# A change to a kernel

A Trainium2 kernel in raw Bass. Each change is traced through the code before it is run; then its result is given, and at the end why.

## The inputs

From the reference program:

~~~python
D_MODEL = 1024
BATCH = 1
SEQ = 1024
DEPTH = 1
MIX_WIDTH = D_MODEL
ATTN_WIDTH = MIX_WIDTH // 2
RET_WIDTH = MIX_WIDTH - ATTN_WIDTH
HEAD_DIM = 64
N_Q_HEADS = ATTN_WIDTH // HEAD_DIM
N_KV_HEADS = 2
GQA_GROUP = N_Q_HEADS // N_KV_HEADS
WINDOW = 128
BLOCK = 128
RET_HEADS = 4
RET_DK = RET_WIDTH // RET_HEADS
RET_DV = RET_WIDTH // RET_HEADS
CHUNK = 128
D_FF = 4 * D_MODEL
EPS = 1e-6
NEG_INF = -1e30
IN_SPLITS = (ATTN_WIDTH, N_KV_HEADS * HEAD_DIM, N_KV_HEADS * HEAD_DIM, RET_HEADS * RET_DK, RET_HEADS * RET_DK, RET_HEADS * RET_DV, RET_WIDTH)
IN_WIDTH = ATTN_WIDTH + 2 * N_KV_HEADS * HEAD_DIM + 2 * RET_HEADS * RET_DK + RET_HEADS * RET_DV + RET_WIDTH
kernel_name = 'hybrid_swa_sink_retention_adaln_block'
_drawn_inputs = setup_inputs
def setup_inputs(seed: int = 0) -> dict:
    key = jax.random.key(seed)
    ks = jax.random.split(key, 14)
    f32 = jnp.float32
    def normal(k, shape, scale):
        return jax.random.normal(k, shape, f32) * scale
    return {
        'x': normal(ks[0], (BATCH, SEQ, D_MODEL), 1.0),
        'c': normal(ks[1], (BATCH, D_MODEL), 1.0),
        'norm1_g': 1.0 + normal(ks[2], (DEPTH, D_MODEL), 0.05),
        'norm2_g': 1.0 + normal(ks[3], (DEPTH, D_MODEL), 0.05),
        'w_ada': normal(ks[4], (DEPTH, D_MODEL, 6 * D_MODEL), 0.5 * D_MODEL ** -0.5),
        'b_ada': normal(ks[5], (DEPTH, 6 * D_MODEL), 0.02),
        'w_in': normal(ks[6], (DEPTH, D_MODEL, IN_WIDTH), D_MODEL ** -0.5),
        'q_norm_g': 1.0 + normal(ks[7], (DEPTH, HEAD_DIM), 0.05),
        'k_norm_g': 1.0 + normal(ks[8], (DEPTH, HEAD_DIM), 0.05),
        'sinks': normal(ks[9], (DEPTH, N_Q_HEADS), 0.5),
        'ret_norm_g': 1.0 + normal(ks[10], (DEPTH, RET_WIDTH), 0.05),
        'w_out': normal(ks[11], (DEPTH, MIX_WIDTH, D_MODEL), MIX_WIDTH ** -0.5),
        'w_mlp1': normal(ks[12], (DEPTH, D_MODEL, D_FF), D_MODEL ** -0.5),
        'w_mlp2': normal(ks[13], (DEPTH, D_FF, D_MODEL), D_FF ** -0.5),
    }
def setup_inputs(seed=0):
    import zlib
    import numpy as np
    out = dict(_drawn_inputs(seed))
    spreads = {}
    factors = {'norm1_g': 3.787,
     'q_norm_g': 8.0,
     'k_norm_g': 8.0,
     'sinks': 200.0,
     'ret_norm_g': 7.364,
     'norm2_g': 8.0}
    for name, (base, spread) in spreads.items():
        noise = np.random.default_rng([zlib.crc32(name.encode()), seed]).standard_normal(out[name].shape)
        drawn = base * np.exp(spread * noise) if base else spread * noise
        out[name] = __import__('jax').numpy.asarray(drawn.astype(out[name].dtype))
    for name, factor in factors.items():
        out[name] = (out[name] * factor).astype(out[name].dtype)
    return out
~~~

## The kernel

This version passes the check below. Parts that the changes do not touch are left out, as marked.

~~~python
from contextlib import ExitStack
import concourse.bass as bass
from concourse import mybir
F32 = mybir.dt.float32
F32R = mybir.dt.float32r
ALU = mybir.AluOpType
ACT = mybir.ActivationFunctionType
AX_X = mybir.AxisListType.X
P = 128
D = 1024
S = 1024
KT = D // P
NB = S // P
HALF = 512
# ... lines 15 to 23 left out
N_OUT = D // P
XS = 4
HK = KT // 2
PAIRS = 16
CHUNK_PAIRS = 4
CHUNKS = PAIRS // CHUNK_PAIRS
# ... lines 30 to 34 left out
B11, B21, T2, T1, T3, B22, NT4 = range(7)
A11, A12, S2, S1, S3, S4, A22 = range(7)
# ... lines 37 to 56 left out
UP_SUMS = [("e25", 0), ("c22", 0), ("c11", 1), ("c11", 0), ("c12", 0), ("e25", 1), ("c22", 1), ("c21", 0), ("c12", 1),
           ("c21", 1), ("c11", 2)]
SQUARES = [("b22", 0), ("b11", 0), ("b12", 0), ("b21", 0), ("b22", 1), ("b11", 1), ("b12", 1)]
for _p in range(2, PAIRS):
    _more = _p + 1 < PAIRS
    UP_COPIES += [("e1", _p + 1)] * _more + [("e5", _p), ("e2", _p)]
    UP_SUMS += [("c11", _p + 1)] * _more + [("e25", _p), ("c22", _p), ("c12", _p), ("c21", _p)]
    SQUARES += [("b21", _p - 1)] + [("b11", 2)] * (_p == 2) + [("b11", _p + 1)] * _more + [("b22", _p), ("b12", _p)]
SQUARES += [("b21", PAIRS - 1)]
def count(table, name, p):
# ... lines 67 to 73 stand in the diff
C_W = 1552
V_C, V_BADA, V_N1, V_N2, V_RET, V_QG, V_KG, V_ROWS = 0, 8, 56, 64, 72, 76, 77, 78
def shape_constants():
    import numpy as np
    c = np.zeros((P, C_W), np.float64)
# ... lines 79 to 92 left out
def hybrid_layer(nc, x, c, norm1_g, norm2_g, w_ada, b_ada, w_in, q_norm_g, k_norm_g, sinks,
                 ret_norm_g, w_out, w_mlp1, w_mlp2, consts, x_spill, out):
    ctx = ExitStack()
    with ctx:
        KB = 1024
        BASE = 16512
        ACTS, REG, WTS, TMPB, TMP = BASE, BASE + 64 * KB, BASE + 160 * KB, BASE + 184 * KB, BASE + 200 * KB
        def at(name, shape, off, dt=F32):
            return nc.alloc_sbuf_tensor_at(name, [P] + shape, dt, offset=off)
        act_hi = at("act_hi", [KT, S], ACTS, F32R)
        act_lo = at("act_lo", [KT, S], ACTS + 32 * KB, F32R)
        proj = at("proj", [N_PROJ, S], REG + 8 * KB)
        x1t = at("x1t", [KT, S], REG)
        CMB = {B11: (ACTS, ACTS + 8 * KB), B22: (ACTS + 16 * KB, ACTS + 24 * KB), B21: (ACTS + 32 * KB, ACTS + 40 * KB),
               T3: (ACTS + 48 * KB, ACTS + 56 * KB), T1: (REG + 32 * KB, REG + 40 * KB), T2: (REG + 48 * KB, REG + 64 * KB),
               NT4: (REG + 56 * KB, REG + 72 * KB)}
        cmb_hi = [at(f"cmb_hi{i}", [HK, HALF], CMB[i][0], F32R) for i in range(7)]
        cmb_lo = [at(f"cmb_lo{i}", [HK, HALF], CMB[i][1], F32R) for i in range(7)]
        cmb_f = [at(f"cmb_f{i}", [HK, HALF], CMB[i][1]) for i in range(7)]
        wm_hi = at("wm_hi", [7 * HK, P], REG + 80 * KB, F32R)
        wm_lo = at("wm_lo", [7 * HK, P], WTS + 8 * KB, F32R)
        wm_f = at("wm_f", [7 * HK, P], WTS + 8 * KB)
        RAW = [[[WTS + (4 * o + 2 * l) * KB for l in range(2)] for o in range(2)],
# ... lines 116 to 121 stand in the diff
        w_lo = at("w_lo", [2, KT, P], WTS + 16 * KB, F32R)
        cst = at("cst", [C_W], TMP)
        small = {}
        o = TMP + C_W * 4
        for name, *shape in (("vec", V_ROWS), ("ct", KT), ("ada", 6 * KT), ("a1", KT), ("a2", KT), ("qg8", 1), ("eps", 1),
# ... lines 127 to 191 left out
        def sem(name):
            return ctx.enter_context(nc.semaphore(name))
# ... lines 194 to 205 left out
        s_evp, s_eva, s_evb, s_rel = (sem(n) for n in ("proj_stored", "out_a_added", "out_b_added", "relu_done"))
# ... lines 207 to 232 left out
        s_h2, s_f2, s_act2 = sem("normed2"), sem("normed2_shifted"), sem("normed2_split")
        s_tf, s_th, s_tl = sem("normed2_sums"), sem("normed2_sums_hi"), sem("normed2_sums_split")
        s_rawm = [sem("mlp_raw_loaded_0"), sem("mlp_raw_loaded_1")]
        s_s, s_whm, s_wlm = sem("weight_sums"), sem("mlp_weights_hi"), sem("mlp_weights_split")
# ... lines 237 to 242 stand in the diff
        out_t = out[0].rearrange("(b p) n -> p b n", p=P)
        block = ctx.enter_context(nc.Block())
        def wait(eng, s, v):
            if not isinstance(v, int) or v > 0:
                eng.wait_ge(s, v)
        def wait_used(eng, t):
            if t >= T_A:
                eng.wait_ge(s_mma, 3 if t == T_A else 2 * min(t - T_A + 1, N_OUT))
            elif t >= 0:
                eng.wait_ge(s_mmp, t + 1)
        def n_loads(t):
            return 2 if TQ <= t < TQ + GQA or T_A <= t < T_B else 1
        def loaded(t):
# ... lines 256 to 262 stand in the diff
            return 4 * (w - 1) + 2 * (i == A12)
        def blocks_of(i):
            return slice(HK * i, HK * (i + 1))
        def hi_of(w, i):
# ... lines 267 to 269 left out
        def slot_free(eng, w, i):
            if is_early(w, i):
                eng.wait_ge(s_mmb, N_OUT + early_tile(w, i) + 2)
            elif w:
# ... lines 274 to 290 left out
        def n_c11(p):
            return count(UP_SUMS, "c11", p)
# ... lines 293 to 298 left out
        def n_c21(p):
            return count(UP_SUMS, "c21", p)
        def n_b11(p):
            return count(SQUARES, "b11", p)
        def n_b22(p):
            return count(SQUARES, "b22", p)
        def n_b12(p):
            return count(SQUARES, "b12", p)
# ... lines 307 to 314 stand in the diff
                ("Z", False, 0, 1), ("X", False, 1, 0))
        ACC1 = 0
        NU = NB * NKV
        T_ATT = TQ + GQA
# ... lines 319 to 321 left out
        OUT_A = [(0, 0), (1, 0), (0, 1), (1, 1)] + [(m, half) for m in range(2, N_OUT) for half in range(2)]
        NORM2_UNITS = {N_OUT + 1: 1, N_OUT + 2: 1, N_OUT + 3: 1, N_OUT + 4: 1, N_OUT + 5: 1, N_OUT + 6: 1, N_OUT + 7: 2}
        assert sum(NORM2_UNITS.values()) == KT
        EARLY_HI = {4: [(0, A11), (0, A12)], 5: [(0, S1)], 6: [(0, S2)], 7: [(0, S4)], 8: [(0, S3), (0, A22)],
# ... lines 326 to 330 left out
        def _(sp):
            sp.dma_start(vrow[V_C:V_C + KT, :], c.rearrange("b (t p) -> (b t) p", p=P)).then_inc(s_c, 16)
            sp.dma_start(cst[:, 0:C_BLK], consts[:, 0:C_BLK]).then_inc(s_id, 16)
            for n in range(NB):
                if n >= XS:
                    sp.wait_ge(s_xtp, n - XS + 1)
                    sp.wait_ge(s_ssq, n - XS + 1)
                sp.dma_start(xin[:, n % XS, :], x[0, n * P:(n + 1) * P, :]).then_inc(s_xin[n], 16)
# ... lines 339 to 344 left out
            def load(slot, src, ks=KT):
                sp.dma_start(w_raw[:, slot, 0:ks, :], src).then_inc(s_raw[slot], 16)
            w_ada_k = w_ada[0].rearrange("(b p) n -> p b n", p=P)
            def load_rows(k):
                for j in range(2):
                    sp.dma_start(ada_rows[k][:, :, j, :], w_ada_k[:, :, j * D + k * P:j * D + (k + 1) * P]).then_inc(s_rows[k], 16)
# ... lines 351 to 363 left out
            for t in range(T_M):
                wait(sp, s_wlo, t - 1)
# ... lines 366 to 380 left out
                if t == 1:
                    for k in range(1, KT - 1):
                        load_rows(k)
                    sp.wait_ge(s_xtp, NB)
                    sp.wait_ge(s_ssq, NB)
                    load_rows(KT - 1)
                    sp.dma_start(cst[:, C_BLK:], consts[:, C_BLK:]).then_inc(s_cst, 16)
                if t == T_B + 2:
                    sp.wait_ge(s_mma, 2 * N_OUT)
                    sp.wait_ge(s_rt, NB)
                    sp.wait_ge(s_inn, NB)
                    sp.wait_ge(s_qd, NB - 1)
                    load_pair(0)
            sp.wait_ge(s_wlo, T_M)
            load_pair(1)
            def store(p, sem_done, dst, src):
                q, j = divmod(p, CHUNK_PAIRS)
                sp.dma_start(h_spill[q, dst, :, j, :].rearrange("i p n -> p i n"), stage[:, src, :]).then_inc(sem_done, 16)
            def store_b11(p):
                sp.wait_ge(s_sq, n_b11(p))
                store(p, s_stb11, slice(0, 1), slice(p % 2, p % 2 + 1))
            def store_b22(p):
                sp.wait_ge(s_sq, n_b22(p))
# ... lines 404 to 421 stand in the diff
                sp.wait_ge(s_wlm, SPLIT[p, A22])
                if p == 1:
                    sp.wait_ge(s_s, 4 * p + 4)
                load_pair(p + 2)
                if p == PAIRS - 1:
                    load_in_place(0, T3)
                    load_in_place(0, T2)
# ... lines 429 to 439 stand in the diff
                if p == 2:
                    store_b11(2)
                if p + 1 < PAIRS:
                    store_b11(p + 1)
                    if p == PAIRS - 2:
                        hidden_stored(0)
                        load_in_place(0, B11)
                        load_in_place(0, B21)
                    store_b22(p)
            for i in (B22, NT4):
                load_in_place(0, i)
            for w in range(PAIRS, 2 * PAIRS):
                q, pp = divmod(w - PAIRS, CHUNK_PAIRS)
                if w + 2 < 2 * PAIRS:
                    sp.wait_ge(s_wlm, SPLIT[w, A22])
                    load_pair(w + 2)
                if w == PAIRS + 1:
# ... lines 457 to 464 stand in the diff
                    load_combination(q + 1, B21, early[1])
                if pp == CHUNK_PAIRS - 1 and q + 1 < CHUNKS:
                    for i in (T2, T1, T3, B22, NT4):
                        load_in_place(q + 1, i)
            for i in range(4):
                sp.wait_ge(s_ost, KT - 1 + i)
                m, half = ((6, 0), (7, 1), (6, 1), (7, 0))[i]
                blocks = slice(half * NB // 2, (half + 1) * NB // 2)
                sp.dma_start(out_t[:, blocks, tokens(m)], ost[m][:, blocks, :]).then_inc(s_last, 16)
            sp.wait_ge(s_last, 64)
        @block.gpsimd
        def _(pool):
# ... lines 477 to 498 left out
            for u in range(4 * KT):
                load_ada2(u)
                if 2 <= u < KT + 2:
                    pool.dma_start(x_spill[u - 2], xt[:, u - 2, :]).then_inc(s_spill, 16)
            def back(m):
                pool.dma_start(x1t[:, m, :], x_spill[m]).then_inc(s_back[m], 16)
# ... lines 505 to 512 left out
            def q_decayed(n):
                wait(pool, s_o, n)
# ... lines 515 to 524 left out
            def weight_sum(w, i):
# ... lines 526 to 532 left out
                elif i == S2:
                    pool.wait_ge(s_s, 4 * w + sum_order(w).index(S1) + 1)
                    pool.tensor_tensor(out, s1, a11[:, :, :], ALU.subtract).then_inc(s_s, 1)
                elif i == S4:
                    pool.wait_ge(s_s, 4 * w + sum_order(w).index(S2) + 1)
                    pool.tensor_tensor(out, a12[:, :, :], s2, ALU.subtract).then_inc(s_s, 1)
                else:
                    pool.tensor_tensor(out, a11[:, :, :], a21[:, :, :], ALU.subtract).then_inc(s_s, 1)
# ... lines 541 to 562 left out
        def _(pe):
# ... lines 564 to 581 left out
            for n in range(NB):
                pe.wait_ge(s_xin[n], 16)
                wait(pe, s_xt, n - 1)
# ... lines 585 to 794 left out
            def x1_sums(half):
# ... lines 796 to 798 left out
                wait(pe, s_sd2, half)
# ... lines 800 to 803 left out
            def x1_spread(half):
                pe.wait_ge(s_diag2, half + 1)
                wait(pe, s_h2, half * KT)
                pe.matmul(ps[:, 6, :], ones[:, :], flat(diag2[:, :, :]), start=True, stop=True).then_inc(s_rinv2, 1)
            for b in range(2 * N_OUT):
# ... lines 809 to 811 left out
                if b < 2:
                    pe.wait_ge(s_eva, 2 * N_OUT - 1 + b)
                elif b < 4:
                    pe.wait_ge(s_kdn if b == 2 else s_rvn, NB)
                wait(pe, s_evb, b - 3)
# ... lines 817 to 848 left out
            def first_products(p):
                if p == 0:
                    pe.wait_ge(s_evb, 2 * N_OUT - 2)
# ... lines 852 to 858 left out
                if p == 0:
                    pe.wait_ge(s_evb, 2 * N_OUT)
                if p == AHEAD:
                    pe.wait_ge(s_cd, n_c12(0))
                elif p > AHEAD:
                    pe.wait_ge(s_cd, n_c11(p - 2))
                product(p, A12, up_bank(p, "W"), True, None if p else normed(2))
            def v_free(p):
                if p == 0:
                    pe.wait_ge(s_sd2, 2)
                elif p == 1:
                    pe.wait_ge(s_cd, n_c11(0))
                elif p == 2:
                    pe.wait_ge(s_cd, n_c21(0))
# ... lines 873 to 877 left out
            def y_free(p):
                if p == 0:
                    pe.wait_ge(s_h2, 2 * KT)
                elif p == 1:
                    pe.wait_ge(s_cd, n_c11(1))
                elif p == 2:
                    pe.wait_ge(s_cd, n_c12(1))
                else:
                    pe.wait_ge(s_cd, n_c21(p - 2))
            for p in range(AHEAD):
                first_products(p)
            for p in range(PAIRS):
                if AHEAD <= p + 1 < PAIRS:
                    first_products(p + 1)
                for i in up_order(p):
# ... lines 893 to 898 left out
                    elif i == S2:
                        pe.wait_ge(s_ec, n_e1(p))
                        product(p, S2, up_bank(p, "X"), False, None if p else normed_sums(4))
                    elif i == S4:
                        pe.wait_ge(s_ec, n_e5(p))
                        product(p, S4, up_bank(p, "V"), False, None if p else normed_sums(6))
                    else:
                        pe.wait_ge(s_cd, n_c22(p))
                        product(p, A22, up_bank(p, "Y"), False, None if p else normed_sums(8))
            def turn(m, half, bank):
                for n in range(NB // 2):
                    tr = pe.transpose(ps[:, bank, tokens(n)], x1t[:, m, tokens(half * NB // 2 + n)], ident)
# ... lines 911 to 917 stand in the diff
                d = w - PAIRS
                q, pp = divmod(d, CHUNK_PAIRS)
                e = 7 * d
                def added(n):
# ... lines 922 to 927 left out
                for i, (bank, first, _, _) in enumerate(DOWN):
                    if i in (S2, S3, S4, A22):
                        added(e + {S2: 1, S3: 3, S4: 4, A22: 5}[i])
                    if q == CHUNKS - 1 and pp:
                        if i in (S2, S4):
                            m = 2 * (pp - 1) + (i == S4)
                            added(e - (i == S2))
                            wait(pe, s_ost, m)
# ... lines 936 to 947 left out
        def _(act):
            def split_hi(t, slot, count):
                ks = k_tiles(t)
                act.wait_ge(s_raw[slot], count)
                if t >= T_B:
                    act.activation(wo_hi[:, t - T_B, :, :], w_raw[:, slot, 0:ks, :], ACT.Copy).then_inc(s_whi, 1)
                    return
                if t == 2:
                    act.wait_ge(s_adap, KT - 1)
                    act.activation(we_hi[:, 0, :, :], w_raw[:, 0, :, :], ACT.Copy).then_inc(s_whi, 1)
                    return
                wait_used(act, t - (4 if t == 4 else 2))
                act.activation(w_hi[:, slot, 0:ks, :], w_raw[:, slot, 0:ks, :], ACT.Copy).then_inc(s_whi, 1)
# ... lines 961 to 969 left out
            def rms_copy(half):
                act.wait_ge(s_rbp, half + 1)
                act.activation(rbc[:, HALVES[half]], ps[:, 6 + half, :], ACT.Copy).then_inc(s_rbc, 1)
            def ada_copy(k):
                act.wait_ge(s_adap, k + 1)
                wait(act, s_col, k - 1)
                act.activation(asb[:, k % 2, :], ps[:, 4 + k % 2, 0:2 * P], ACT.Copy).then_inc(s_asb, 1)
# ... lines 977 to 981 left out
            for n in range(NB):
                act.wait_ge(s_xin[n], 16)
                wait(act, s_ssq, n - 1)
# ... lines 985 to 991 left out
            act.activation(vec[:, :], ps[:, 5, 0:V_ROWS], ACT.Copy).then_inc(s_vec, 1)
# ... lines 993 to 1033 left out
            def probs_copy(n):
                b0 = 0 if n else 1
                act.wait_ge(s_pt, n + 1)
                wait(act, s_pv, n)
                act.activation(prt[:, b0:, :, :].rearrange("p b g n -> p (b g n)"),
                               ps[:, 4 + 2 * b0:8, :].rearrange("p b n -> p (b n)"), ACT.Copy).then_inc(s_pe, 1)
# ... lines 1040 to 1047 left out
            for t in range(N_PROJ):
# ... lines 1049 to 1072 left out
                act.activation(proj[:, t, :], bank_pair(t % 2), ACT.Silu if RG <= t < RV else ACT.Copy).then_inc(s_evp, 1)
                if t < T_ATT and t != TV:
                    squares(t)
            def ret_v(n):
                act.wait_ge(s_rt, n + 1)
                wait(act, s_o, n)
                wait(act, s_kv, n)
                act.activation(flat(rvn[:, :, :]), ps[:, 3, :], ACT.Copy).then_inc(s_rvn, 1)
            def ret_hi(n):
                act.wait_ge(s_rvl, n + 1)
                act.activation(act_hi[:, HK:, tokens(n)], rvl[:, :, :], ACT.Copy).then_inc(s_rhi, 1)
            def ret_norm(n):
# ... lines 1085 to 1087 left out
                wait(act, s_ot, n)
# ... lines 1089 to 1114 left out
            def weight_hi(w, i):
                out = hi_of(w, i)
                if i in (A11, A12, A22):
# ... lines 1118 to 1120 left out
                    act.activation(out, raw_of(w)[o][l][:, :, :], ACT.Copy).then_inc(s_whm, 1)
                else:
                    act.wait_ge(s_s, 4 * w + sum_order(w).index(i) + 1)
                    act.activation(out, wm_f[:, blocks_of(i), :], ACT.Copy).then_inc(s_whm, 1)
# ... lines 1125 to 1128 left out
            def norm2_first():
                k = unit[0]
                act.wait_ge(s_h2, unit[0] + 1)
                shifted(cmb_f[T2 if k < HK else NT4][:, k % HK, :])
                shifted(cmb_hi[B11 if k < HK else B21][:, k % HK, :]).then_inc(s_f2, 1)
                unit[0] += 1
            def norm2_second():
                k = unit[0] - KT
                act.wait_ge(s_h2, unit[0] + 1)
                if k < HK:
                    shifted(cmb_f[T3][:, k, :]).then_inc(s_f2, 1)
                else:
                    shifted(cmb_f[B22][:, k - HK, :])
                    shifted(cmb_hi[B22][:, k - HK, :]).then_inc(s_f2, 1)
                unit[0] += 1
            def sums_hi(n, i, part):
                act.wait_ge(s_tf, n)
                if i in (T2, NT4):
                    act.wait_ge(s_pd, PRODUCT[1 if i == T2 else 2, A12])
                h = halves_of(part)
                act.activation(cmb_hi[i][:, h, :], cmb_f[i][:, h, :], ACT.Copy).then_inc(s_th, 1)
            for b in range(2 * N_OUT):
# ... lines 1151 to 1157 left out
                act.wait_ge(s_evb, b + 1)
# ... lines 1159 to 1162 left out
                act.activation(sq2[:, b % 2, :], x1t[:, m, HALVES[half]], ACT.Square).then_inc(s_sq2, 1)
# ... lines 1164 to 1171 left out
            def e1(p):
                act.wait_ge(s_pd, PRODUCT[p, A11])
                if p == 0:
                    act.wait_ge(s_ss2, 2)
                if p >= 2:
                    act.wait_ge(s_tt, 4 * (p - 2) + 1)
                    act.wait_ge(s_stb11, 16 * p)
                act.activation(stage[:, p % 2, :], up_bank(p, "X"), ACT.Copy).then_inc(s_ec, 1)
            def e5(p):
                act.wait_ge(s_pd, PRODUCT[p, S1])
                if p:
                    act.wait_ge(s_tt, 4 * (p - 1) + 3)
                    act.wait_ge(s_stb22, 16 * p)
                act.activation(stage[:, ST_B22, :], up_bank(p, "V"), ACT.Copy).then_inc(s_ec, 1)
            def e2(p):
                act.wait_ge(s_cd, n_e25(p))
                if p:
# ... lines 1189 to 1194 stand in the diff
                act.wait_ge(s_pd, PRODUCT[PAIRS - 1 + CHUNK_PAIRS * q, i])
                for part in range(2):
                    act.activation(cmb_hi[i][:, halves_of(part), :], src[:, halves_of(part), :], ACT.Copy).then_inc(s_ch, 1)
            for _ in range(3):
                norm2_second()
            sums_hi(1, T1, 0)
# ... lines 1201 to 1203 left out
            sums_hi(2, T1, 1)
# ... lines 1205 to 1210 left out
            sums_hi(4, T2, 0)
            sums_hi(6, T2, 1)
            e5(0)
            sums_hi(7, NT4, 0)
            sums_hi(8, NT4, 1)
            e2(0)
            for p in range(PAIRS):
                if p >= 2:
                    weight_hi(p, A22)
                    if p == 2:
# ... lines 1221 to 1228 stand in the diff
                weight_hi(p + 1, S3)
                weight_hi(p + 1, S1)
                if p == 0:
# ... lines 1232 to 1243 stand in the diff
                    combination_hi(0, B21)
            def stage_out(m):
                act.wait_ge(s_ftr, 2 * m + 2)
                if m == 4:
                    act.wait_ge(s_wlm, SPLIT[2 * PAIRS - 1, A22])
                act.activation(ost[m][:, :, :].rearrange("p (h b) n -> p h (b n)", h=2),
                               ps[:, TURN_BANK:TURN_BANK + 2, :], ACT.Copy).then_inc(s_ost, 1)
            for w in range(PAIRS, 2 * PAIRS):
                q, pp = divmod(w - PAIRS, CHUNK_PAIRS)
                more, ends = w + 1 < 2 * PAIRS, pp == CHUNK_PAIRS - 1 and q + 1 < CHUNKS
                weight_hi(w, A22)
# ... lines 1255 to 1258 left out
                if pp == 0:
                    combination_hi(q, B22)
                if ends:
                    combination_hi(q + 1, B11)
                if more:
                    weight_hi(w + 1, A12)
                if pp == 0:
                    combination_hi(q, NT4)
                if ends:
                    combination_hi(q + 1, B21)
                if q == CHUNKS - 1 and pp:
# ... lines 1270 to 1278 stand in the diff
                if more:
                    weight_hi(w + 1, S2)
                if ends:
# ... lines 1282 to 1287 stand in the diff
                act.activation(flat(ost[m][:, half * NB // 2:(half + 1) * NB // 2, :]), ps[:, bank, :],
                               ACT.Copy).then_inc(s_ost, 1)
        @block.vector
        def _(dve):
# ... lines 1292 to 1296 left out
            def split_lo(t, slot):
                ks = k_tiles(t)
                dve.wait_ge(s_whi, t + 1)
                if t >= T_B:
                    m = t - T_B
                    dve.tensor_tensor(wo_lo[:, m, :, :], w_raw[:, slot, 0:ks, :], wo_hi[:, m, :, :].bitcast(F32),
                                      ALU.subtract).then_inc(s_wlo, 1)
                    return
                if t == 2:
                    dve.tensor_tensor(we_lo[:, 0, :, :], w_raw[:, 0, :, :], we_hi[:, 0, :, :].bitcast(F32),
                                      ALU.subtract).then_inc(s_wlo, 1)
                    return
                dve.tensor_tensor(w_lo[:, slot, 0:ks, :], w_raw[:, slot, 0:ks, :], w_hi[:, slot, 0:ks, :].bitcast(F32),
                                  ALU.subtract).then_inc(s_wlo, 1)
# ... lines 1311 to 1362 left out
            def scaled(k, half):
                if k == 0:
                    dve.wait_ge(s_rbc, half + 1)
                wait(dve, s_act1, 2 * (k - 2) + half + 1)
                dve.scalar_tensor_tensor(out=ht1[:, k % 2, HALVES[half]], in0=xt[:, k, HALVES[half]], scalar=a1[:, k:k + 1],
                                         in1=rbc[:, HALVES[half]], op0=ALU.mult, op1=ALU.mult).then_inc(s_t1, 1)
            def modulated_lo(k):
                for half in range(2):
                    dve.wait_ge(s_hi1, 2 * k + half + 1)
                    dve.scalar_tensor_tensor(out=act_lo[:, k, HALVES[half]], in0=ht1[:, k % 2, HALVES[half]],
                                             scalar=ada[:, k:k + 1], in1=act_hi[:, k, HALVES[half]].bitcast(F32),
                                             op0=ALU.add, op1=ALU.subtract).then_inc(s_act1, 1)
# ... lines 1375 to 1378 left out
            for k in range(KT):
                modulation(k)
                scaled(k, 0)
                if k == 0:
                    first_lo(0, slice(0, 1)).then_inc(s_wk, 1)
                scaled(k, 1)
                modulated_lo(k)
                if k == 0:
                    first_lo(1, slice(0, 1)).then_inc(s_wk, 1)
                    first_lo(0, slice(1, KT)).then_inc(s_wlo, 1)
                    first_lo(1, slice(1, KT)).then_inc(s_wlo, 1)
# ... lines 1390 to 1556 left out
            def weight_lo(w, i):
                dve.wait_ge(s_whm, SPLIT[w, i])
                if i in (A11, A12, A22):
                    o, l = ((0, 0), (0, 1), (1, 1))[(A11, A12, A22).index(i)]
                    src = raw_of(w)[o][l][:, :, :]
                else:
                    dve.wait_ge(s_s, 4 * w + sum_order(w).index({S1: S2, S2: S4}.get(i, i)) + 1)
                    src = wm_f[:, blocks_of(i), :]
                dve.tensor_tensor(lo_of(w, i), src, hi_of(w, i).bitcast(F32), ALU.subtract).then_inc(s_wlm, 1)
            unit = [0]
            def normed2():
# ... lines 1568 to 1571 left out
                wait(dve, s_f2, u - 1)
                dve.scalar_tensor_tensor(out=ht2[:, u % 2, :], in0=x1t[:, k, HALVES[half]], scalar=a2[:, k:k + 1],
                                         in1=ps[:, 6, :], op0=ALU.mult, op1=ALU.mult).then_inc(s_h2, 1)
                unit[0] += 1
            def norm2_diag(half):
                dve.wait_ge(s_sd2, half + 1)
                link(dve.reciprocal(rs2[:, half, :], sd2[:, half, :]))
                wait(dve, s_rinv2, half)
                dve.tensor_tensor(diag2[:, :, :], ident.unsqueeze(1).broadcast_to([P, HK, P]),
                                  rs2[:, half, :].unsqueeze(2).broadcast_to([P, HK, P]), ALU.mult).then_inc(s_diag2, 1)
            def norm2_lo(n):
                dve.wait_ge(s_f2, 2 * n + 2)
                i, h = (B11 if n < 2 else B21), halves_of(n % 2)
                dve.tensor_tensor(cmb_lo[i][:, h, :], cmb_f[T2 if n < 2 else NT4][:, h, :], cmb_hi[i][:, h, :].bitcast(F32),
                                  ALU.subtract).then_inc(s_act2, 1)
# ... lines 1587 to 1590 left out
            for b in range(2 * N_OUT):
# ... lines 1592 to 1595 left out
                dve.scalar_tensor_tensor(out=x1t[:, m, HALVES[half]], in0=ps[:, b % 4, :],
                                         scalar=ada[:, 2 * KT + m:2 * KT + m + 1], in1=x1t[:, m, HALVES[half]],
                                         op0=ALU.mult, op1=ALU.add).then_inc(s_evb, 1)
# ... lines 1599 to 1607 left out
            def sums_f(i, part):
                h = halves_of(part)
                t1, t2, t3, b22, nt4 = (cmb_f[c][:, h, :] for c in (T1, T2, T3, B22, NT4))
                if i == T1:
                    dve.wait_ge(s_f2, KT + 2 * part + 2)
                    dve.tensor_tensor(t1, t3, t2, ALU.subtract).then_inc(s_tf, 1)
                elif i == T3:
                    dve.wait_ge(s_f2, KT + HK + 2 * part + 2)
                    dve.tensor_tensor(t3, b22, t3, ALU.subtract).then_inc(s_tf, 1)
                elif i == T2:
                    dve.wait_ge(s_tf, 2 * part + 3)
                    dve.tensor_tensor(t2, t3, t2, ALU.add).then_inc(s_tf, 1)
                else:
                    dve.wait_ge(s_tf, 2 * part + 4)
                    dve.tensor_tensor(nt4, nt4, t2, ALU.subtract).then_inc(s_tf, 1)
            def sums_lo(n, i, part):
                wait(dve, s_th, n)
                h = halves_of(part)
                dve.tensor_tensor(cmb_lo[i][:, h, :], cmb_f[i][:, h, :], cmb_hi[i][:, h, :].bitcast(F32),
                                  ALU.subtract).then_inc(s_tl, 1)
            def c11(p):
                dve.wait_ge(s_pd, PRODUCT[p, A12])
                dve.wait_ge(s_ec, n_e1(p))
                dve.tensor_tensor(stage[:, p % 2, :], up_bank(p, "W"), stage[:, p % 2, :], ALU.add).then_inc(s_cd, 1)
            def e25(p):
                dve.wait_ge(s_pd, PRODUCT[p, S2])
                dve.wait_ge(s_ec, n_e5(p))
                dve.tensor_tensor(stage[:, ST_B22, :], up_bank(p, "X"), stage[:, ST_B22, :], ALU.add).then_inc(s_cd, 1)
            def c22(p):
                dve.wait_ge(s_cd, n_e25(p))
                dve.tensor_tensor(stage[:, ST_B22, :], up_bank(p, "Y"), stage[:, ST_B22, :], ALU.add).then_inc(s_cd, 1)
            def c12(p):
                dve.wait_ge(s_pd, PRODUCT[p, S4])
                dve.wait_ge(s_ec, n_e2(p))
                wait(dve, s_stt, 16 * p)
                dve.tensor_tensor(stage[:, ST_T3, :], up_bank(p, "V"), stage[:, ST_B21, :], ALU.add).then_inc(s_cd, 1)
            def c21(p):
                dve.wait_ge(s_pd, PRODUCT[p, A22])
                dve.tensor_tensor(stage[:, ST_B21, :], up_bank(p, "Y"), stage[:, ST_B21, :], ALU.add).then_inc(s_cd, 1)
            def squared(slot, done):
                dve.wait_ge(s_cd, done)
                dve.scalar_tensor_tensor(out=stage[:, slot, :], in0=stage[:, slot, :], scalar=0.0, in1=stage[:, slot, :],
                                         op0=ALU.max, op1=ALU.mult).then_inc(s_sq, 1)
# ... lines 1651 to 1656 stand in the diff
                dve.tensor_tensor(stage[:, ST_T2, :], b22, stage[:, ST_T1, :], ALU.subtract).then_inc(s_tt, 1)
            def last_sum(p):
                dve.wait_ge(s_sq, n_b21(p))
# ... lines 1660 to 1665 stand in the diff
                h = halves_of(part)
                dve.tensor_tensor(cmb_lo[i][:, h, :], src[:, h, :], cmb_hi[i][:, h, :].bitcast(F32),
                                  ALU.subtract).then_inc(s_clo, 1)
            def both_lo(q, i):
                combination_lo(q, i, 0)
                combination_lo(q, i, 1)
            norm2_diag(1)
            norm2_lo(HK - 1)
            weight_lo(2, A11)
# ... lines 1675 to 1709 left out
            squared(ST_B22, n_c22(0))
            squared(0, n_c11(0))
            weight_lo(1, S2)
            squared(ST_T3, n_c12(0))
            hidden_sums(0)
            weight_lo(1, S4)
            e25(1)
            c22(1)
            c21(0)
            squared(ST_B21, n_c21(0))
# ... lines 1720 to 1725 stand in the diff
            weight_lo(2, S1)
            c12(1)
            squared(ST_T3, n_c12(1))
            weight_lo(2, S2)
            c21(1)
            for p in range(2, PAIRS):
# ... lines 1732 to 1747 stand in the diff
                    squared(ST_B22, n_c22(p))
                    weight_lo(p + 1, S3)
# ... lines 1750 to 1761 stand in the diff
            def last_pair():
                p = PAIRS - 1
                squared(ST_B22, n_c22(p))
                yield
                c12(p)
                yield
                squared(ST_T3, n_c12(p))
                c21(p)
                yield
                hidden_sums(p)
                yield
# ... lines 1773 to 1781 stand in the diff
                                         scalar=ada[:, 5 * KT + m:5 * KT + m + 1], in1=x1t[:, m, HALVES[half]],
                                         op0=ALU.mult, op1=ALU.add).then_inc(s_evd, 1)
            remains = last_pair()
# ... lines 1785 to 1855 stand in the diff
_INS = ["x", "c", "norm1_g", "norm2_g", "w_ada", "b_ada", "w_in", "q_norm_g", "k_norm_g", "sinks", "ret_norm_g",
        "w_out", "w_mlp1", "w_mlp2"]
def kernel(**inputs):
    import numpy as np
# ... lines 1860 to 1869 left out
    args.append(nc.dram_tensor("x_spill", (KT, P, S), F32, kind="Internal").ap())
# ... lines 1871 to 1874 left out
~~~

## The check

Each version is built for the chip and then run in the instruction-level simulator with its race detector on. The run must end, and the outputs must be finite and agree with the reference within bounds. A version can fail by a data race, a semaphore race, a deadlock, NaN or inf, wrong values, a read of memory that it has not written, or a refusal by the build. The simulator fills memory that was never written with NaN and refuses most reads of bytes that still belong to an earlier tile.

## Change 1, to the kernel above

~~~diff
--- before.py
+++ after.py
@@ -67,7 +67,9 @@
     return table.index((name, p)) + 1
 def sum_order(w):
     return (S1, S2, S4, S3) if w == 0 else (S3, S1, S2, S4) if w == 1 else (S1, S3, S2, S4)
-STORED = (B11, B22, T1, T2, T3, B21, NT4)
+STORED = (B11, B22, T1, T3, B21, NT4)
+STORED_SPLIT = (T2,)
+PIECES = (B11, B21, T1, T3, B22, NT4)
 C_ID, C_BLK, C_DIST, C_DEC, C_QDEC, C_KDEC = 0, 128, 256, 512, 1024, 1536
 C_CHUNK = 1540
 C_SLOPE = 1544
@@ -116,6 +118,7 @@
                [[REG + 94 * KB, WTS + 22 * KB], [TMP + KB, TMP + 3 * KB]]]
         raw = [[[at(f"raw{b}{o}{l}", [HK, P], RAW[b][o][l]) for l in range(2)] for o in range(2)] for b in range(2)]
         stage = at("stage", [8, HALF], TMPB)
+        sums_high = at("sums_high", [len(STORED_SPLIT), HALF], REG + 28 * KB, F32R)
         early = [at(f"early{i}", [HK, HALF], TMPB + 8 * i * KB) for i in range(2)]
         w_raw = at("w_raw", [2, KT, P], WTS)
         w_hi = at("w_hi", [2, KT, P], WTS + 8 * KB, F32R)
@@ -237,6 +240,9 @@
         s_pd, s_ec, s_cd = sem("product_done"), sem("product_copied"), sem("up_sum_done")
         s_sq, s_tt = sem("squares_written"), sem("hidden_sums_written")
         s_stb11, s_stb22, s_stt, s_stb21 = (sem("b11_stored"), sem("b22_stored"), sem("hidden_sums_stored"), sem("b21_stored"))
+        s_hth, s_htl = sem("hidden_sums_hi"), sem("hidden_sums_lo")
+        s_sth, s_stl = sem("hidden_sums_hi_stored"), sem("hidden_sums_lo_stored")
+        s_x1out, s_x1in = sem("x1_tile_spilled"), sem("x1_tile_back")
         s_cl = [sem(f"combination_loaded_{i}") for i in range(7)]
         s_ch, s_clo, s_evd = sem("combination_hi"), sem("combination_split"), sem("down_product_added")
         s_ftr, s_ost = sem("final_transposed"), sem("out_staged")
@@ -256,7 +262,9 @@
             return 16 * sum(n_loads(v) for v in range(t % 2, t + 1, 2))
         def k_tiles(t):
             return HK if T_A <= t < T_M else KT
-        h_spill = nc.dram_tensor("h_spill", (CHUNKS, 7, P, CHUNK_PAIRS, HALF), F32, kind="Internal").ap()
+        h_spill = nc.dram_tensor("h_spill", (CHUNKS, len(STORED), P, CHUNK_PAIRS, HALF), F32, kind="Internal").ap()
+        split_spill = nc.dram_tensor("split_spill", (CHUNKS, 2, len(STORED_SPLIT), P, CHUNK_PAIRS, HALF), F32,
+                                     kind="Internal").ap()
         def is_early(w, i):
             return w in (1, 2) and i in (A11, A12)
         def early_tile(w, i):
@@ -307,8 +315,9 @@
         def n_b21(p):
             return count(SQUARES, "b21", p)
         ST_B22, ST_T1, ST_T2, ST_T3, ST_B21, ST_NT4 = 2, 3, 4, 5, 6, 7
+        SPLIT_SLOTS = slice(ST_T2 + 1 - len(STORED_SPLIT), ST_T2 + 1)
         def piece(q, i, part):
-            return 14 * q + 2 * i + part + 1
+            return 2 * len(PIECES) * q + 2 * PIECES.index(i) + part + 1
         def halves_of(part):
             return slice(2 * part, 2 * part + 2)
         DOWN = (("X", True, 0, 0), ("W", True, 0, 0), ("X", False, 0, 1), ("Z", True, 1, 1), ("X", False, 1, 1),
@@ -404,18 +413,33 @@
                 store(p, s_stb22, slice(1, 2), slice(ST_B22, ST_B22 + 1))
             def store_sums(p):
                 sp.wait_ge(s_tt, 4 * p + 3)
-                store(p, s_stt, slice(2, 5), slice(ST_T1, ST_T3 + 1))
+                store(p, s_stt, slice(2, 4), slice(ST_T1, ST_T3 + 1, 2))
             def store_b21(p):
                 sp.wait_ge(s_tt, 4 * p + 4)
-                store(p, s_stb21, slice(5, 7), slice(ST_B21, ST_NT4 + 1))
+                store(p, s_stb21, slice(len(STORED) - 2, len(STORED)), slice(ST_B21, ST_NT4 + 1))
+            def store_split(p):
+                q, j = divmod(p, CHUNK_PAIRS)
+                sp.wait_ge(s_hth, p + 1)
+                sp.dma_start(split_spill[q, 0, :, :, j, :].rearrange("i p n -> p i n"),
+                             sums_high[:, :, :].bitcast(F32)).then_inc(s_sth, 16)
+                sp.wait_ge(s_htl, p + 1)
+                sp.dma_start(split_spill[q, 1, :, :, j, :].rearrange("i p n -> p i n"),
+                             stage[:, SPLIT_SLOTS, :]).then_inc(s_stl, 16)
             def load_combination(q, i, dst):
                 sp.dma_start(dst[:, :, :], h_spill[q, STORED.index(i)]).then_inc(s_cl[i], 16)
             def load_in_place(q, i):
                 sp.wait_ge(s_pd, PRODUCT[PAIRS - 1 + CHUNK_PAIRS * q, i])
-                load_combination(q, i, cmb_f[i])
+                if i in STORED_SPLIT:
+                    n = STORED_SPLIT.index(i)
+                    sp.dma_start(cmb_hi[i][:, :, :].bitcast(F32), split_spill[q, 0, n]).then_inc(s_cl[i], 16)
+                    sp.dma_start(cmb_lo[i][:, :, :].bitcast(F32), split_spill[q, 1, n]).then_inc(s_cl[i], 16)
+                else:
+                    load_combination(q, i, cmb_f[i])
             def hidden_stored(q):
-                for s in (s_stb11, s_stb22, s_stt, s_stb21):
+                for s in (s_stb11, s_stb22, s_stt, s_stb21, s_sth, s_stl):
                     sp.wait_ge(s, 16 * CHUNK_PAIRS * (q + 1))
+            sp.wait_ge(s_evb, 2 * N_OUT)
+            sp.dma_start(x_spill[KT - 1], x1t[:, KT - 1, :]).then_inc(s_x1out, 16)
             for p in range(PAIRS):
                 if p == PAIRS - 1:
                     load_in_place(0, T1)
@@ -429,11 +453,14 @@
                 if p:
                     store_sums(p - 1)
                     store_b21(p - 1)
+                    if p > 1:
+                        store_split(p - 1)
                 if p == 0:
                     store_b22(0)
                     store_b11(0)
                     continue
                 if p == 1:
+                    store_split(0)
                     store_b22(1)
                     store_b11(1)
                     continue
@@ -457,8 +484,12 @@
                     store_b22(PAIRS - 1)
                     store_sums(PAIRS - 1)
                     store_b21(PAIRS - 1)
+                if w == PAIRS + 2:
+                    store_split(PAIRS - 1)
+                    sp.wait_ge(s_sth, 16 * PAIRS)
+                    sp.dma_start(x1t[:, KT - 1, :], x_spill[KT - 1]).then_inc(s_x1in, 16)
                 if pp == 1 and q + 1 < CHUNKS:
-                    hidden_stored(q + 1 if q else CHUNKS - 1)
+                    hidden_stored(q + 1)
                     if q:
                         sp.wait_ge(s_clo, piece(q, B21, 1))
                     load_combination(q + 1, B11, early[0])
@@ -911,7 +942,10 @@
                 tr.then_inc(s_ftr, 1)
             def hidden_there(q, i):
                 def wait_part(j):
-                    if j % 2 == 0:
+                    if i in STORED_SPLIT:
+                        if j == 0:
+                            pe.wait_ge(s_cl[i], 32 * (q + 1))
+                    elif j % 2 == 0:
                         pe.wait_ge(s_clo, piece(q, i, j // 2))
                 return wait_part
             for w in range(PAIRS, 2 * PAIRS):
@@ -1189,6 +1223,13 @@
                     act.wait_ge(s_tt, 4 * (p - 1) + 4)
                     act.wait_ge(s_stb21, 16 * p)
                 act.activation(stage[:, ST_B21, :], up_bank(p, "X"), ACT.Copy).then_inc(s_ec, 1)
+            def hidden_hi(p):
+                act.wait_ge(s_tt, 4 * p + 3)
+                if p == 0:
+                    act.wait_ge(s_h2, 2 * KT)
+                    act.wait_ge(s_x1out, 16)
+                wait(act, s_sth, 16 * p)
+                act.activation(sums_high[:, :, :], stage[:, SPLIT_SLOTS, :], ACT.Copy).then_inc(s_hth, 1)
             def combination_hi(q, i):
                 act.wait_ge(s_cl[i], 16 * (q + 1))
                 src = early[(B11, B21).index(i)] if q and i in (B11, B21) else cmb_f[i]
@@ -1221,8 +1262,11 @@
                         e1(2)
                     if p + 1 < PAIRS:
                         e1(p + 1)
+                        hidden_hi(p - 1)
                 if p:
                     e5(p)
+                if p == 1:
+                    hidden_hi(0)
                 if p and p + 1 < PAIRS:
                     weight_hi(p + 2, A11)
                     weight_hi(p + 2, A12)
@@ -1232,12 +1276,13 @@
                     weight_hi(1, A22)
                 elif p + 1 < PAIRS:
                     e2(p)
+                else:
+                    hidden_hi(p - 1)
+                if p == PAIRS - 1:
+                    combination_hi(0, T1)
                 weight_hi(p + 1, S2)
-                if p == PAIRS - 1:
-                    combination_hi(0, T2)
                 weight_hi(p + 1, S4)
                 if p == PAIRS - 1:
-                    combination_hi(0, T1)
                     e2(p)
                 if p == PAIRS - 2:
                     combination_hi(0, B11)
@@ -1270,9 +1315,6 @@
                     stage_out(2 * pp - 2)
                 if more:
                     weight_hi(w + 1, S3)
-                if ends:
-                    combination_hi(q + 1, T2)
-                if more:
                     weight_hi(w + 1, S1)
                 if q == CHUNKS - 1 and pp:
                     stage_out(2 * pp - 1)
@@ -1282,6 +1324,8 @@
                     combination_hi(q + 1, T1)
                 if more:
                     weight_hi(w + 1, S4)
+                if w == PAIRS + 1:
+                    hidden_hi(PAIRS - 1)
             for i, (m, half, bank) in enumerate(((6, 0, TURN_BANK), (7, 1, TURN_BANK + 1), (6, 1, LAST_BANK),
                                                   (7, 0, LAST_BANK + 1))):
                 act.wait_ge(s_ftr, 2 * (KT - 2) + i + 1)
@@ -1651,6 +1695,7 @@
             def hidden_sums(p):
                 b11, b12, b22 = stage[:, p % 2, :], stage[:, ST_T3, :], stage[:, ST_B22, :]
                 dve.wait_ge(s_sq, n_b12(p))
+                wait(dve, s_stl, 16 * p)
                 dve.tensor_tensor(stage[:, ST_T1, :], b12, b11, ALU.subtract).then_inc(s_tt, 1)
                 dve.tensor_tensor(stage[:, ST_T3, :], b22, b12, ALU.subtract).then_inc(s_tt, 1)
                 dve.wait_ge(s_tt, 4 * p + 1)
@@ -1660,6 +1705,11 @@
                 dve.wait_ge(s_tt, 4 * p + 3)
                 wait(dve, s_stb21, 16 * p)
                 dve.tensor_tensor(stage[:, ST_NT4, :], stage[:, ST_B21, :], stage[:, ST_T2, :], ALU.subtract).then_inc(s_tt, 1)
+            def hidden_lo(p):
+                dve.wait_ge(s_hth, p + 1)
+                dve.wait_ge(s_tt, 4 * p + 4)
+                dve.tensor_tensor(stage[:, SPLIT_SLOTS, :].bitcast(F32R), stage[:, SPLIT_SLOTS, :], sums_high[:, :, :].bitcast(F32),
+                                  ALU.subtract).then_inc(s_htl, 1)
             def combination_lo(q, i, part):
                 dve.wait_ge(s_ch, piece(q, i, part))
                 src = early[(B11, B21).index(i)] if q and i in (B11, B21) else cmb_f[i]
@@ -1720,6 +1770,7 @@
             last_sum(0)
             weight_lo(3, A11)
             weight_lo(3, A12)
+            hidden_lo(0)
             squared(ST_B22, n_c22(1))
             squared(1, n_c11(1))
             weight_lo(2, S3)
@@ -1732,16 +1783,19 @@
                 weight_lo(p, S4)
                 weight_lo(p, A22)
                 hidden_sums(p - 1)
+                squared(ST_B21, n_c21(p - 1))
+                last_sum(p - 1)
+                if p == 2:
+                    c11(2)
+                    squared(0, n_c11(2))
                 if p + 1 < PAIRS:
-                    squared(ST_B21, n_c21(p - 1))
-                    last_sum(p - 1)
-                    if p == 2:
-                        c11(2)
-                        squared(0, n_c11(2))
                     c11(p + 1)
                     squared((p + 1) % 2, n_c11(p + 1))
+                    hidden_lo(p - 1)
                     weight_lo(p + 2, A11)
                     weight_lo(p + 2, A12)
+                else:
+                    both_lo(0, B11)
                 e25(p)
                 c22(p)
                 if p + 1 < PAIRS:
@@ -1750,12 +1804,12 @@
                     c12(p)
                     squared(ST_T3, n_c12(p))
                 else:
-                    both_lo(0, B11)
-                    squared(ST_B21, n_c21(p - 1))
-                    last_sum(p - 1)
                     both_lo(0, B21)
                     weight_lo(p + 1, S3)
                 weight_lo(p + 1, S1)
+                if p + 1 == PAIRS:
+                    hidden_lo(p - 1)
+                    both_lo(0, T1)
                 weight_lo(p + 1, S2)
                 if p + 1 < PAIRS:
                     c21(p)
@@ -1773,9 +1827,13 @@
                 squared(ST_B21, n_c21(p))
                 last_sum(p)
                 yield
+                hidden_lo(p)
+                yield
             def add_product(w, i):
                 bank, _, o, half = DOWN[i]
                 m, e = 2 * ((w - PAIRS) % CHUNK_PAIRS) + o, 7 * (w - PAIRS) + i
+                if (w, i) == (PAIRS + CHUNK_PAIRS - 1, 0):
+                    dve.wait_ge(s_x1in, 16)
                 dve.wait_ge(s_pd, PRODUCT[w, i])
                 wait(dve, s_evd, e)
                 dve.scalar_tensor_tensor(out=x1t[:, m, HALVES[half]], in0=down_bank(w, bank),
@@ -1785,71 +1843,53 @@
             for w in range(PAIRS, 2 * PAIRS):
                 q, pp = divmod(w - PAIRS, CHUNK_PAIRS)
                 more, ends = w + 1 < 2 * PAIRS, pp == CHUNK_PAIRS - 1 and q + 1 < CHUNKS
-                if pp == 0:
-                    if w == PAIRS:
-                        add_product(w, 0)
-                        both_lo(0, T2)
-                        both_lo(0, T1)
-                    combination_lo(q, T3, 0)
-                    add_product(w, 1)
-                    add_product(w, 2)
-                    combination_lo(q, T3, 1)
-                    weight_lo(w, S4)
-                    combination_lo(q, B22, 0)
-                    add_product(w, 3)
-                    combination_lo(q, B22, 1)
-                    weight_lo(w, A22)
-                    add_product(w, 4)
-                    combination_lo(q, NT4, 0)
-                    combination_lo(q, NT4, 1)
-                    weight_lo(w + 1, A11)
-                    add_product(w, 5)
-                    weight_lo(w + 1, A12)
-                    weight_lo(w + 1, S3)
-                    weight_lo(w + 1, S1)
-                    add_product(w, 6)
-                    weight_lo(w + 1, S2)
-                    continue
                 weight_lo(w, S4)
                 weight_lo(w, A22)
+                if pp == 0:
+                    combination_lo(q, T3, 0)
                 add_product(w, 0)
-                if more:
+                if pp == 0:
+                    combination_lo(q, T3, 1)
+                elif more:
                     weight_lo(w + 1, A11)
                 add_product(w, 1)
-                if ends:
+                if pp == 0:
+                    weight_lo(w + 1, A11)
+                    combination_lo(q, B22, 0)
+                elif ends:
                     both_lo(q + 1, B11)
                 elif more:
                     weight_lo(w + 1, A12)
                 add_product(w, 2)
-                if ends:
+                if pp == 0:
+                    combination_lo(q, B22, 1)
+                    weight_lo(w + 1, A12)
+                elif ends:
                     weight_lo(w + 1, A12)
                     both_lo(q + 1, B21)
                 elif w == PAIRS + 1:
                     next(remains)
                 add_product(w, 3)
-                if w == PAIRS + 1:
+                if pp == 0:
+                    both_lo(q, NT4)
+                elif w == PAIRS + 1:
                     next(remains)
                 add_product(w, 4)
                 if w == PAIRS + 1:
                     next(remains)
                 if more:
                     weight_lo(w + 1, S3)
-                if ends:
-                    both_lo(q + 1, T2)
                 add_product(w, 5)
-                if ends:
-                    add_product(w, 6)
-                    weight_lo(w + 1, S1)
-                    weight_lo(w + 1, S2)
-                    add_product(w + 1, 0)
-                    both_lo(q + 1, T1)
-                    continue
                 if w == PAIRS + 1:
                     next(remains)
                 if more:
                     weight_lo(w + 1, S1)
+                if ends:
+                    both_lo(q + 1, T1)
                 add_product(w, 6)
                 if w == PAIRS + 1:
+                    next(remains)
+                if w == PAIRS + 2:
                     next(remains)
                 if more:
                     weight_lo(w + 1, S2)
~~~

### Trace

1. Hunks in order.
- `STORED` loses T2 and B22 stays; `STORED_SPLIT = (T2,)` and `PIECES` (six entries) are new.
- `sums_high` is [1, 512] F32R at REG + 28 KB.
- Six semaphores are new.
- `h_spill` has 6 rows; `split_spill` is a new DRAM tensor.
- `piece` counts 12 per chunk.
- SP: `store_sums` stores slots 3 and 5 only. `store_split`, a split T2 load and an x1 tile 7 spill are new.
- SP down loop: `store_split(15)` and the x1 reload at w = 18; `hidden_stored(q + 1)` replaces `hidden_stored(q + 1 if q else CHUNKS - 1)`.
- PE: T2 parts wait for `s_cl` at 32(q+1).
- ACT: `hidden_hi` is added, `combination_hi` of T2 removed, T1 moved.
- DVE: `hidden_sums` waits for `s_stl`; `hidden_lo` is added; the final loops are reordered, with a wait on `s_x1in`.

2. `sums_high`, bytes. `x1t` starts at REG and has 4 KB per tile, so tile 7 covers REG+28 KB to REG+32 KB. `sums_high` takes 2 KB of it. The spill waits for `s_evb` at 16, so all of x1 is written. The first ACT write waits for `s_h2` at 16 (normed2 has read tile 7) and `s_x1out` at 16. The reload follows `store_split(15)`, which waits for `s_htl` at 16 (DVE's last read), and then `s_sth` at 256. DVE first adds into m = 7 at w = 19 (pp = 3, o = 1), after `s_x1in` at (19, 0). This tile closes.

3. Reuse of `sums_high` across pairs. `hidden_hi(p)` waits for `s_tt` at 4p+3 and `s_sth` at 16p. Does DVE's read in `hidden_lo(p-1)` precede it? `hidden_sums(p)` waits for `s_stl` at 16p, and that store waited for `s_htl` at p, so increment 4p+3 comes after the read. For p = 1: `s_stl` 16, `s_htl` 1. Ordered.

4. Slot ST_T2 = 4. `hidden_lo(p)` rewrites it in place after `s_tt` 4p+4, so `last_sum(p)` has read the full value. ACT's read precedes it through `s_hth`. Its next writer is `hidden_sums(p+1)`, held by `s_stl`. Within the up loop the slot is ordered.

5. Row indices. STORED = B11, B22, T1, T3, B21, NT4. `store_sums` writes rows 2..3 from slots 3 and 5 (T1, T3). `store_b21` writes rows 4..5 from slots 6 and 7. Right.

6. Piece order. ACT for chunk 0: B11 and B21 at p = 14, T1 at p = 15, then T3, B22, NT4. This equals PIECES. DVE: B11, B21, T1, then T3, B22, NT4. For chunk 1 at w = 19: B11, B21, T1. Counts agree at 12q + 2 index + part + 1. The T3 call on ACT lies in lines left out.

7. The changed wait at w = 17. What did `hidden_stored(CHUNKS - 1)` hold back for q = 0? It waited for 16·4·4 = 256 on each store semaphore, meaning every pair stored. Now the argument is 1, so each semaphore needs only 16·4·2 = 128, met once pairs 0 to 7 are stored. That suffices for reading chunk 1 from DRAM. The destination must be looked at too.

8. Destination bytes. `stage = at("stage", [8, HALF], TMPB)` covers TMPB to TMPB+16 KB, 2 KB per slot. `early{i}` is [4, 512] at `TMPB + 8 * i * KB`. So `early[0]` is slots 0 to 3 and `early[1]` is slots 4 to 7. The early loads overwrite the whole stage.

9. SP by hand at w = 17 (q = 0, pp = 1). It issues `store_b22(15)` (reads slot 2), `store_sums(15)` after `s_tt` 63 (slots 3 and 5), `store_b21(15)` after `s_tt` 64 (slots 6 and 7). The branch `w == PAIRS + 2` is not taken. Then `hidden_stored(1)`: thresholds 128, already met. `if q:` is false, so no `s_clo` wait. Next, `load_combination(q + 1, B11, early[0])` writes slots 0 to 3 and `load_combination(q + 1, B21, early[1])` writes slots 4 to 7.

10. Does anything order those loads behind the stores of pair 15? Both come from SP. The Trainium skill's page on DMA engines states that DMAs on one queue are not ordered among themselves and that only the completion semaphore gives an order. A wait at 256 on `s_stt`, `s_stb22` and `s_stb21` would be needed and is gone. Store reads of slots 2, 3, 5, 6, 7 and the loads' writes to them are unordered.

11. Slot 4 is worse. `hidden_hi(15)` on ACT runs at the end of its w = 17 body and reads slot 4. `hidden_lo(15)` on DVE is the extra `next(remains)` at w = 18 and writes it. `store_split(15)` on SP is issued at w = 18, after the load of `early[1]`. None of these is awaited before the load. The T2 residue of pair 15 and part of B21 of chunk 1 can both be destroyed. This follows from the program order of SP itself.

12. Could a hang come sooner? SP at w = 17 waits for `s_tt` 64, from `last_sum(15)`, the fifth `next` on DVE, at the end of its w = 17 body; the generator has six yields with the new one, and the six calls fit. At p = 15 `store_split(14)` waits for `hidden_hi(14)` and `hidden_lo(14)`, both in the p = 15 bodies before the w = 16 work. `both_lo(0, T1)` needs the T1 load, which SP issues first at p = 15, once the S2 product is done. `hidden_sums(15)` needs `s_stl` 240, issued in that same SP body. No cycle appears in the printed lines.

13. Legality. The DVE subtraction writes F32R through a bitcast, from two SBUF inputs; the DMAs have F32 on both sides, so there is no cast. T2 has two loads on one semaphore, waited at the full 32(q+1); chunk q+1's loads are issued only after a PRODUCT wait of chunk q, so the count is not ambiguous.

14. Weighing. Forecast: the earliest fault, and one present on every schedule, is the unordered overwrite of `stage` by the early loads at w = 17. Wrong values could follow from it, but the race detector should report the overlapping accesses first.

Verdict before the run: it fails with a data race (chance of passing: 3 in 100).

### Result

The version deadlocked.

~~~text
DeadlockException: Deadlock detected!
simulate(): machine quiescent with 8 timeline(s) still parked — deadlock:
  Core 0: ACT waits for SP, SP waits for ACT.
  Core 0: ACT is stuck at I-7760 (Activation, kernel.py:1213): b11_stored (Sem232) is 32 and must be >= 48. SP I-355 (DMACopy, kernel.py:407) would add 16, but comes 2 instructions after I-351, where SP is stuck; 13 more instructions would add to it.
  Core 0: SP is stuck at I-351 (DMACopy, kernel.py:423): hidden_sums_hi (Sem236) is 1 and must be >= 2. ACT I-7763 (Activation, kernel.py:1232) would add 1, but comes 2 instructions after I-7760, where ACT is stuck; 14 more instructions would add to it.
  Core 0: PE is stuck at I-4063 (EventSemaphore, just before kernel.py:596): product_copied (Sem228) is 7 and must be >= 9. ACT I-7760 (Activation, kernel.py:1213) would add 1, but ACT is stuck at it; 40 more instructions would add to it.
  Core 0: PL is stuck at I-949 (EventSemaphore, just before kernel.py:569): product_done (Sem227) is 21 and must be >= 22. PE I-4075 (Matmult, kernel.py:598) would add 1, but comes 12 instructions after I-4063, where PE is stuck; 202 more instructions would add to it.
  Core 0: DVE is stuck at I-9871 (TensorTensor, kernel.py:1675): product_copied (Sem228) is 7 and must be >= 8. ACT I-7760 (Activation, kernel.py:1213) would add 1, but ACT is stuck at it; 40 more instructions would add to it.
~~~

## Trying a fix

ACT stops in `e1(3)`: `b11_stored` is 32 and must reach 48, so pair 2's B11 store is missing. SP stops in `store_split(1)`: `hidden_sums_hi` is 1 and must reach 2. In ACT's body 2, `e1(p + 1)` precedes the new `hidden_hi(p - 1)`; in SP's body 2, the new `store_split(p - 1)` precedes `store_b11(2)`. Each engine waits for the other. Later pairs escape, because `store_b11(p + 1)` runs one body earlier. This repair issues pair 2's B11 store before that split store; DVE squares B11 of pair 2 before `c11(3)`, so no ACT reordering is needed. Behind this stands the overwrite of steps 7 to 11: chunk 1's early loads must follow `store_split(15)` and wait for all six store counts at 256, hence w = 18.

~~~diff
--- before.py
+++ after.py
@@ -454,4 +454,6 @@
                     store_sums(p - 1)
                     store_b21(p - 1)
+                    if p == 2:
+                        store_b11(2)
                     if p > 1:
                         store_split(p - 1)
@@ -465,6 +467,4 @@
                     store_b11(1)
                     continue
-                if p == 2:
-                    store_b11(2)
                 if p + 1 < PAIRS:
                     store_b11(p + 1)
@@ -489,6 +489,6 @@
                     sp.wait_ge(s_sth, 16 * PAIRS)
                     sp.dma_start(x1t[:, KT - 1, :], x_spill[KT - 1]).then_inc(s_x1in, 16)
-                if pp == 1 and q + 1 < CHUNKS:
-                    hidden_stored(q + 1)
+                if pp == (1 if q else 2) and q + 1 < CHUNKS:
+                    hidden_stored(q + 1 if q else CHUNKS - 1)
                     if q:
                         sp.wait_ge(s_clo, piece(q, B21, 1))
~~~

The store that `e1(3)` needs now depends only on `c11(2)` and its square, both ahead of the blocked work. At w = 18 the early loads follow completed reads of every stage slot, and ACT first needs them at w = 19. The new risk is SP waiting there for DVE's end of w = 18, but pairs 19 and 20 are already requested. Left-out waits and orders could hide another cycle or race, so passing is likely rather than certain. Chance of passing: 77 in 100.

The patched version passed the check.

The run confirms the moved store and moved early loads together; neither move was tested alone, and the patched version was not run on a chip. The patch cures both faults; it gives up issuing chunk 1's early loads at w = 17 and the lowered wait for q = 0. In the forecast, "depends only on `c11(2)` and its square" is false: SP still passes `s_wlm`, `s_tt` 7 and `s_tt` 8 first. It is also too strict that the early loads must wait for all six counts: the stores that `s_sth` counts read `sums_high`, not `stage`.

## Why change 1 failed

Each engine passes its waits in program order, so a wait added to SP must not need an engine that is held by a later SP instruction. Before the change, `store_b11(2)` followed `store_b21(1)`, whose `s_tt` count DVE reaches without `e1(3)`. A chip would hang too, since the waits cannot be met; the Trainium skill's page on debugging hangs names unsatisfiable semaphore waits as a cause.

The trace in hindsight. Step 12 went wrong. It tested w = 17 and p = 15 and closed with "No cycle appears in the printed lines", but never ran the added `store_split(p - 1)` at p = 2, the first trip through `if p > 1:`. Step 3 looked only at reuse of `sums_high`, not at what stands before `hidden_hi` on ACT. Step 12 also named the wrong product for the T1 load: `load_in_place` waits for `PRODUCT[..., i]` with i = T1 = 3, which is S1; S2 is index 2, that of T2.

Step 14 therefore ranked wrongly: the race it names at w = 17 lies beyond the stop and was not run. Step 10 says too much: within one ring a later write comes after an earlier read, so the plain stores of pair 15 are unordered with the loads only where their packets lie on different engines. Step 11 needs no such condition: at w = 17 nothing orders the load of `early[1]` against the slot 4 accesses of `hidden_hi(15)` and `hidden_lo(15)`, and `store_split(15)` comes after it. The patched version issues the early loads at w = 18, behind that store, and waits for 256 on all six semaphores.

To carry over. When a wait is added to an in-order queue, list what stands after it, in the same loop body and in later ones, and check for every trip, the special ones first (here p = 2), whether the engine that feeds the new wait needs one of those later instructions first, directly or through another engine.
